# A change to a kernel

A Trainium2 kernel in raw Bass. Each change is traced through the code before it is run; then its result is given, and at the end why.

## The inputs

From the reference program:

~~~python
D_MODEL = 1024
BATCH = 1
SEQ = 512
DEPTH = 2
CHUNK = 64
Q_BLOCK = 128
RMS_EPS = 1e-6
ROPE_THETA = 500000.0
MLA_ROPE_THETA = 10000.0
MACARON_WEIGHT = 0.5
N_MOD = 9
D_FF = 2816
FOX_HEADS = 8
FOX_HD = 64
FOX_GATE_BIAS = 3.0
DSA_HEADS = 8
DSA_HD = 64
DSA_ROT = DSA_HD // 4
IDX_HEADS = 4
IDX_HD = 64
IDX_ROT = IDX_HD // 4
DSA_TOPK_MAX = 256
MLA_HEADS = 8
MLA_NOPE = 128
MLA_ROPE = 64
MLA_V = 128
MLA_Q_LORA = 384
MLA_KV_LORA = 256
MLA_DOWN = MLA_Q_LORA + MLA_KV_LORA + MLA_ROPE
HYB_SIZES = (FOX_HEADS * FOX_HD, FOX_HEADS * FOX_HD, FOX_HEADS * FOX_HD, FOX_HEADS,
             DSA_HEADS * DSA_HD, DSA_HEADS * DSA_HD, DSA_HEADS * DSA_HD,
             IDX_HEADS * IDX_HD, IDX_HEADS, IDX_HD)
HYB_IN = sum(HYB_SIZES)
HYB_OUT = FOX_HEADS * FOX_HD + DSA_HEADS * DSA_HD
N_EVEN = (DEPTH + 1) // 2
N_ODD = DEPTH // 2
D_FF_2 = 4 * D_MODEL
EPS = 1e-6
NEG_BIG = -1e30
M_HEADS = 4
M_DIM = D_MODEL // 16
M_WIDTH = M_HEADS * M_DIM
M_CONV = 4
M_CHUNK = 128
def setup_inputs(seed=0):
    out = dict(first_inputs(seed))
    for name, value in second_inputs(seed + 1).items():
        if name != "x":
            out[name + "_2"] = value
    return out
def setup_inputs(seed=0):
    import zlib
    import numpy as np
    out = dict(_drawn_inputs(seed))
    spreads = {}
    factors = {'norm_g': 5.083,
     'fox_b_f': 3.504,
     'mla_q_norm': 8.0,
     'mla_kv_norm': 8.0,
     'mlstm_norm_g_2': 8.0,
     'diff_q_norm_g_2': 7.515,
     'diff_k_norm_g_2': 7.57,
     'diff_subln_g_2': 4.37,
     'hgrn_lb_param_2': 3.283,
     'hgrn_norm_g_2': 8.0}
    for name, (base, spread) in spreads.items():
        noise = np.random.default_rng([zlib.crc32(name.encode()), seed]).standard_normal(out[name].shape)
        drawn = base * np.exp(spread * noise) if base else spread * noise
        out[name] = __import__('jax').numpy.asarray(drawn.astype(out[name].dtype))
    for name, factor in factors.items():
        out[name] = (out[name] * factor).astype(out[name].dtype)
    return out
~~~

## The kernel

This version passes the check below. Parts that the changes do not touch are left out, as marked.

~~~python
import math
from contextlib import ExitStack
import numpy as np
import concourse.bass as bass
from concourse import mybir
F32 = mybir.dt.float32
F32R = mybir.dt.float32r
I32 = mybir.dt.int32
U32 = mybir.dt.uint32
ALU = mybir.AluOpType
ACT = mybir.ActivationFunctionType
AX = mybir.AxisListType
# ... lines 13 to 16 left out
DC = D // P
# ... lines 18 to 23 left out
TOPK = 128
NEG = -1e30
LOWEST = -3e38
RMS_EPS = 1e-6
FOX_H = 8
DSA_H = 8
IDX_H = 4
MLA_H = 8
DIFF_H = 4
RING = 4
SLAB = 16 * P
UP0 = 8
DIRECT = (0, 4)
ANGLES = (26, 27, 24, 23)
FIRST = 6
N_ADA = DEPTH * N_MOD * D // 256
CONSTS = [("ones", P), ("eps", 1), ("invf16", 1), ("invf64", 1), ("ident", P), ("blk64", P), ("rot16", P),
          ("rot64", P), ("causal", T), ("chunk", T), ("sel4", 2 * P)]
EARLY = 2 * P + 3
CONSTS2 = [("tri", P), ("levels", 8 * P), ("diff_cos", T), ("diff_sin", T), ("lam", DEPTH * 4 * 64)]
def _offsets(table):
    off, n = {}, 0
    for name, width in table:
        off[name] = (n, width)
        n += width
    return off, n
COFF, NCONST = _offsets(CONSTS)
COFF2, NCONST2 = _offsets(CONSTS2)
SMALL = [("norm_g", DEPTH * 3 * DC), ("final_g", DC), ("norm1", DEPTH * DC), ("norm2", DEPTH * DC),
         ("q_norm", 3), ("kv_norm", 2), ("conv", DEPTH * 4 * 4), ("mnorm", DEPTH),
         ("qn", DEPTH), ("kn", DEPTH), ("subln", DEPTH), ("lb", DEPTH * 2), ("hnorm", DEPTH),
         ("cond", DC), ("foxb", 1), ("gateb", DEPTH * 2)]
SOFF, NSMALL = _offsets(SMALL)
def slab_loop(eng, n, body, chains=(), unroll=RING, peel=None):
    peel = n % unroll if peel is None else min(peel, n)
    for r in range(peel):
        body(r, 0)
    turns = (n - peel) // unroll
    done = peel
    if turns >= 2:
        for ch, per in chains:
            ch.enter(per * unroll)
        with eng.Fori(0, turns) as it:
            for ch, _ in chains:
                ch.it = it
            for u in range(unroll):
                body(peel + u, it)
        for ch, _ in chains:
            ch.leave(turns)
        done += turns * unroll
    for r in range(done, n):
        body(r, 0)
class Chain:
    def __init__(self, eng, sem):
        self.eng, self.sem, self.n = eng, sem, 0
        self.it, self.per, self.base = None, 0, 0
    def enter(self, per):
        self.base, self.per = self.n, per
    def leave(self, turns):
        assert self.n - self.base == self.per, (self.n - self.base, self.per)
        self.n = self.base + self.per * turns
        self.it = None
    def __call__(self, ins):
        self.n += 1
        ins.then_inc(self.sem, 1)
        self.eng.wait_ge(self.sem, self.n if self.it is None else self.it * self.per + self.n)
class Place:
    def __init__(self, eng, sems):
        self.eng, self.sems = eng, sems
        self.slab = self.group = self.ada = 0
        self.cut = 0
# ... lines 95 to 101 stand in the diff
        self.seen[name] = self.seen.get(name, 0) + n
        self.eng.wait_ge(self.sems(name), self.seen[name])
    def passed(self, name, n=1):
        self.seen[name] = self.seen.get(name, 0) + n
    def groups_taken(self):
        if self.group:
            self.eng.wait_ge(self.sems("lin_taken0"), (self.group + 1) // 2)
        if self.group > 1:
            self.eng.wait_ge(self.sems("lin_taken1"), self.group // 2)
    def chunk_final(self, c, per):
        g = self.group - DC // per + c // per
        if self.group:
            self.eng.wait_ge(self.sems(f"lin_taken{g % 2}"), g // 2 + 1)
class Fresh:
    def __init__(self, high, first, late=0):
        self.high, self.first, self.late = high, first, late
def at(value, it, per):
    return value if isinstance(it, int) else it * per + value
HYB_ORDER = (8, 9, 4, 5, 6, 7, 0, 1, 2, 3)
IN_ORDER = (10, 3, 4, 5, 6, 8, 7, 0, 1, 9, 2)
FQ, FK, DQ, DK, IQ, IK, GT, FV, DV = 0, 4, 8, 12, 16, 18, 19, 20, 24
CQ, CKV, KR, QN, QR, KN, MV = 0, 3, 5, 6, 14, 18, 26
XQ, XK, XO, AQ, AK, HQ, HF, HG, GI, GF, XV, AV, HV, SP = 0, 2, 4, 6, 10, 14, 16, 18, 20, 21, 22, 24, 28, 30
def build(nc, x, small, consts, consts2, pos, adab, w, out):
    with ExitStack() as ctx:
        sems = {}
        def s(name):
            if name not in sems:
                sems[name] = ctx.enter_context(nc.semaphore(name))
            return sems[name]
        place = {}
        def sb(name, shape, dt=F32):
            place[name] = -(-place.get("end", nc.sbuf_base) // 32) * 32
            place["end"] = place[name] + 4 * int(np.prod(shape[1:]))
            assert place["end"] <= nc.sbuf_usable_end, (name, place["end"], nc.sbuf_usable_end)
            return nc.alloc_sbuf_tensor_at(name, shape, dt, offset=place[name])
        def over(name, shape, base, chunk=0):
            return nc.alloc_sbuf_tensor_at(name, shape, F32R, offset=place[base] + 4 * T * chunk)
        h = sb("h", [P, DC, T])
        u = sb("u", [P, DC, T])
        big = sb("big", [P, 32, T])
        wk = sb("wk", [P, 6, T])
        tabs = sb("tabs", [P, 4, T])
        ring = sb("ring", [P, RING, SLAB])
        S = sb("S", [P, 2, T])
        E = sb("E", [P, 4, T])
        ET = sb("ET", [P, 2, T])
        ada_in = sb("ada_in", [P, 2, DC * 256])
        ada_acc = sb("ada_acc", [P, 256])
        cst = sb("cst", [P, NCONST])
        sm = sb("sm", [P, NSMALL])
        mod = sb("mod", [P, N_ADA * 2])
        modb = sb("modb", [P, N_ADA * 2])
        gain = sb("gain", [P, DC])
        gate = sb("gate", [P, DC])
        tmp = sb("tmp", [P, 2, 2 * T])
        rt = sb("rt", [P, T])
        rstd = sb("rstd", [P, T])
        sq = sb("sq", [P, 2, T])
        st = sb("st", [P, 64])
        stat = sb("stat", [P, 4, 4])
        csil = sb("csil", [P, DC])
        tokw = sb("tokw", [P, 4 * NB])
        quads = sb("quads", [P, 32])
        ada_cols = sb("ada_cols", [P, 14 * 8])
        u_lo = over("u_lo", [P, DC, T], "u")
        Z = nc.alloc_sbuf_tensor_at("Z", [P, 4, T], F32, offset=place["rt"])
        u_hi1 = over("u_hi1", [P, DC, T], "big", 28)
        u_hi2 = over("u_hi2", [P, DC, T], "wk")
        kv_high = over("kv_high", [P, 2, T], "wk", 4)
        w_lo = over("w_lo", [P, RING, SLAB], "ring")
# ... lines 173 to 178 left out
        LP = [ctx.enter_context(nc.psum_tensor(f"LP{i}", [P, 2, T], F32)) for i in range(2)]
# ... lines 180 to 216 left out
        R = tabs[:, 3, :]
# ... lines 218 to 236 left out
        def sp_(name, a=0, n=1):
            return sm[:, SOFF[name][0] + a:SOFF[name][0] + a + n]
# ... lines 239 to 248 left out
        def ffn_order(up, down, ada, more=0):
            return [(up + "a", FC // 2, DC * 256, ada, 1), (down + "a", DC, FC // 2 * P, more, 1),
                    (up + "b", FC // 2, DC * 256, ada, 1), (down + "b", DC, FC // 2 * P, 0, 1)]
# ... lines 252 to 261 left out
        WIDTH = {name: (n, width, ada) for name, n, width, ada, _ in ORDER}
# ... lines 263 to 285 left out
            return w_hi[:, q % 2, 0:width]
        def mixed_high(name, c):
            if name == "hybo":
                return big_r[:, FQ + c if c < 4 else DQ + c - 4, :]
            return big_r[:, QN + c if name == "mlao" else AV + c, :]
        def beside(pl, name):
            n, _, ada = WIDTH[name]
            return min(ada, N_ADA - (UP0 + 1) - pl.ada) if ada else 0
        def ada_batch(pl):
            first, end = pl.cols, UP0 + pl.ada + (UP0 + 1 + pl.ada == N_ADA)
            pl.cols = end
            return first, end - first
        def peeled(pl, name, n, n_ada):
            if name in SLAB_ORDER:
                return n
            return 4 if pl.slab == 0 or name in ("up0a", "up1a") else n_ada if 0 < n_ada < n else None
        SLAB_ORDER = {"hyb": HYB_ORDER, "in0": IN_ORDER, "in1": IN_ORDER}
        def ada_home(a):
            if a < FIRST:
                return big[:, 4 * a:4 * a + 4, :].rearrange("p a b -> p (a b)")
            return ada_in[:, a % 2, :]
        def first_ada(eng, a):
            if a < FIRST:
                eng.wait_ge(s(f"ada_first{a}"), 16)
            else:
                eng.wait_ge(s(f"ada_in{a % 2}"), 16)
            return ada_home(a)
        block = ctx.enter_context(nc.Block())
        @block.sync
        def _(sp):
            pl = Place(sp, s)
            def load_ada(a, it):
                if a < FIRST:
                    sp.dma_start(ada_home(a), w["ada"][a]).then_inc(s(f"ada_first{a}"), 16)
                    return
                if a >= FIRST + 2:
                    sp.wait_ge(s("ada_summed"), at(a - 1, it, RING))
                src = w["ada"][a] if isinstance(it, int) else w["ada"][it * RING + a]
                sp.dma_start(ada_in[:, a % 2, :], src).then_inc(s(f"ada_in{a % 2}"), 16)
            def load_first(slab):
                name, _, width, _, _ = ORDER[0]
                sp.dma_start(ring[:, slab, 0:width], w[name][slab]).then_inc(s(f"w_in{slab}"), 16)
            sp.dma_start(sm[:, :], small).then_inc(s("small_in"), 16)
            load_ada(0, 0)
            load_ada(1, 0)
            sp.dma_start(cst[:, 0:EARLY], consts[:, 0:EARLY]).then_inc(s("early_in"), 16)
            load_ada(2, 0)
            load_ada(3, 0)
            sp.dma_start(h[:, :, :], x).then_inc(s("x_in"), 16)
            load_ada(4, 0)
            load_ada(5, 0)
            load_ada(6, 0)
            load_first(0)
            load_ada(7, 0)
            sp.dma_start(modb[:, :], adab).then_inc(s("bias_in"), 16)
            load_first(1)
            sp.dma_start(posi, pos).then_inc(s("pos_in"), 16)
            load_first(2)
            sp.dma_start(cst[:, EARLY:], consts[:, EARLY:]).then_inc(s("const_in"), 16)
            load_first(3)
            load_ada(UP0, 0)
            consts2_at = "gu11a"
            for name, n, width, _, _ in ORDER:
                n_ada = beside(pl, name)
                if name == consts2_at:
                    sp.wait_ge(s("ada_summed"), N_ADA)
                    sp.dma_start(cst2[:, 0:NCONST2], consts2).then_inc(s("const2_in"), 16)
                def load(k, it):
                    slab = pl.slab + k
                    if slab >= RING:
                        sp.wait_ge(s("lin_done"), at(slab - RING + 1, it, RING))
# ... lines 357 to 365 stand in the diff
                g = GROUPS - DC + c
                sp.wait_ge(s(f"lin_taken{g % 2}"), g // 2 + 1)
                sp.dma_start(out[:, c:c + 1, :], h[:, c:c + 1, :]).then_inc(s("out_stored"), 16)
            sp.wait_ge(s("out_stored"), 16 * DC)
        @block.tensor
        def _(pe):
            pl = Place(pe, s)
            def mm(o, lhsT, rhs, start=True, stop=True):
                return pe.matmul(o, lhsT=lhsT, rhs=rhs, start=start, stop=stop)
            def ada_columns(a, n):
                pe.wait_ge(s("ada_summed"), a + n)
                cols = ada_cols[:, 0:8 * n].rearrange("p (i j) -> p i j", j=4)
                for j in range(4):
                    last = mm(XB[3][32 * j:32 * j + 32, 0:2 * n], quads[:, :], cols[:, :, j])
                last.then_inc(s("ada_col"), 1)
            def linear(name, kind, src, after=None, fresh=None, amid=None):
                n, width, _ = WIDTH[name]
                n_ada = beside(pl, name)
                cut = name in CUT
                def products(o, c, n_c, a, b):
                    passes = ((a[0], b[0]), (a[0], b[1]), (a[1], b[0])) if cut else ((a, b),)
                    for i, (x_, y_) in enumerate(passes):
                        last = mm(o, x_, y_, start=c == 0 and i == 0, stop=c == n_c - 1 and i == len(passes) - 1)
                    return last
                def body(k, it):
                    slab, group = pl.slab + k, pl.group + k
                    slot, p = slab % RING, group % 2
                    if group >= 2:
                        pe.wait_ge(s(f"lin_taken{p}"), at(group // 2, it, RING // 2))
                    if cut:
                        if BESIDE[pl.cut + k]:
                            pe.wait_ge(s("wo_cut"), wo_cuts(pl.cut + k))
                        else:
                            pe.wait_ge(s("w_cut"), at(normal_cuts(pl.cut + k), it, RING))
                        high, rest = w_high(pl.cut + k, width), w_lo[:, slot, 0:width]
                    else:
                        pe.wait_ge(s(f"w_in{slot}"), at(16 * (slab // RING + 1), it, 16))
                    r = ring[:, slot, 0:width]
                    def weights(cols):
                        return (high[:, cols], rest[:, cols]) if cut else r[:, cols]
                    def tokens_of(c, b):
                        return tuple(x_[:, blk(b)] for x_ in src(c)) if cut else src(c)[:, blk(b)]
                    if kind == "down":
                        for c in range(width // P):
                            last = products(LP[p][:, 0, :], c, width // P, weights(blk(c)), src(c))
                    elif kind == "fm" and k == 0 and fresh is not None:
                        n_c = width // 256
                        def cols(c, f):
                            return slice(c * 256 + f * P, c * 256 + f * P + P)
                        for c in range(n_c):
                            pe.wait_ge(s("u_high"), fresh.first + c + 1)
                            for f in range(2):
                                mm(LP[p][:, f, :], high[:, cols(c, f)], fresh.high[:, c, :], start=c == 0, stop=False)
                                mm(LP[p][:, f, :], rest[:, cols(c, f)], fresh.high[:, c, :], start=False, stop=False)
                        if fresh.late:
                            total_sum(fresh.late)
                        for c in range(n_c):
                            pe.wait_ge(s("u_ready"), fresh.first + c + 1)
                            for f in range(2):
                                last = mm(LP[p][:, f, :], high[:, cols(c, f)], u_lo[:, c, :], start=False,
                                          stop=c == n_c - 1)
                    elif kind == "fm":
                        for c in range(width // 256):
                            for f in range(2):
                                last = products(LP[p][:, f, :], c, width // 256,
                                                weights(slice(c * 256 + f * P, c * 256 + f * P + P)), src(c))
                            if amid and c == width // 512 - 1:
                                amid(k)
                    else:
                        for b in range(NB):
                            for c in range(width // 256):
# ... lines 437 to 443 left out
                slab_loop(pe, n, body, peel=peeled(pl, name, n, n_ada))
                pl.slab += n
                pl.group += n
                pl.ada += n_ada
                if n_ada and kind == "fm":
# ... lines 449 to 507 left out
            def late_norm(twice=False):
                fresh = Fresh(u_hi2, pl.ur, 2 if twice else 1)
# ... lines 510 to 604 left out
            for a in range(UP0):
                o = XB[3][:, 2 * a:2 * a + 2]
                if a == UP0 - 1:
# ... lines 608 to 784 left out
            for l in range(DEPTH):
                src, fresh = late_norm(twice=l == 0)
# ... lines 787 to 978 left out
                def out_products(k, chunks):
# ... lines 980 to 988 left out
                    for c in chunks:
                        u_high, u_rest = src(c)
                        for f in range(2):
                            o, cols = LP[p][:, f, :], slice(c * 256 + f * P, c * 256 + f * P + P)
                            mm(o, high[:, cols], u_high, start=c == 2, stop=False)
                            mm(o, rest[:, cols], u_high, start=False, stop=False)
                            last = mm(o, high[:, cols], u_rest, start=False, stop=c == 1)
# ... lines 996 to 1030 left out
        def _(act):
# ... lines 1032 to 1052 left out
            def layer(name, take=None, last=False, behind=None):
# ... lines 1054 to 1060 left out
                slab_loop(act, n - 2, body, peel=n if name in SLAB_ORDER else None)
# ... lines 1062 to 1080 left out
            def late_chunk(c, gains, twice):
# ... lines 1082 to 1085 left out
                if twice:
                    if c >= 3:
                        act.wait_ge(s("second_added"), c - 2)
                    f(square_home(c, True, True), h[:, c, :], ACT.Square, scale=sp_("final_g", c)).then_inc(s("seconds"), 1)
            def final_chunk(k):
                if k < DC - 2:
# ... lines 1092 to 1096 left out
                    late_chunk(k, gain, True)
            def late_rms(gains, per=1, cut_at=(7,), twice=False):
                act.wait_ge(s("total_ready"), pl.seen.get("total_ready", 0))
                for c in range(DC - 2 if twice else 0, DC):
                    for j, chunk in enumerate(cut_at):
                        if chunk == c:
                            high(pl.cut + j)
                    pl.chunk_final(c, per)
                    late_chunk(c, gains, twice)
                pl.passed("sq_added", DC - 3 if per == 2 else DC - 2)
                for q in range(len(cut_at), 2):
                    high(pl.cut + q)
                pl.got("total_ready")
                if pl.norm:
                    act.wait_ge(s("rstd_ready"), pl.norm)
                f(rt4, XB[1][:, 0:NB], ACT.Sqrt, scale=1.0 / D, bias=cc("eps")).then_inc(s("rt_ready"), 1)
                pl.norm += 1
                if twice:
                    pl.got("second_mean")
                    f(mean4, mean4, ACT.Sqrt, bias=cc("eps")).then_inc(s("second_root"), 1)
            def hrms(per=1, cut_at=(7,)):
                if pl.norm:
                    act.wait_ge(s("total_ready"), pl.seen.get("total_ready", 0))
                for c in range(DC):
                    for j, chunk in enumerate(cut_at):
# ... lines 1122 to 1129 left out
                if DC in cut_at:
# ... lines 1131 to 1137 left out
            def ffn(l, j, up, down, per=1):
                cut_at = (4, 6) if per == 2 else (DC,) if up == "gu00" else (7,)
                hrms(per, cut_at)
                for q in range(len(cut_at), 2):
# ... lines 1142 to 1229 left out
            f(csil[:, :], sp_("cond", 0, DC), ACT.Silu).then_inc(s("cond_ready"), 1)
# ... lines 1231 to 1241 left out
                if k == 3:
                    pl.got("gate_abs")
                    f(hyb_row(2), hyb_row(2), ACT.Exp, scale=-1.0).then_inc(s("scalar_chain"), 1)
                    pl.got("scalar_chain")
                    f(hyb_row(2), hyb_row(2), ACT.Ln, bias=1.0).then_inc(s("gate_ln"), 1)
                if k >= 6:
                    index_relus(2 * (k - 6))
                if k == 9:
                    take_gates(0, [XB[1], XB[2]])
            def take_gates(first, banks):
                for i, bank in enumerate(banks):
                    act.wait_ge(s("cum_spread"), first + i + 1)
                    f(cum_tile(first + i), bank[:, :], ACT.Copy).then_inc(s("cum_taken"), 1)
            def values_beside(k, it):
                if k < 2:
                    index_relus(8 + 2 * k)
                if k == 0:
                    take_gates(2, [XB[1], XB[2]])
            layer("hyb", gates_and_index)
            layer("hybv", values_beside, last=True)
            def cut_output(name, c):
                pl.got("o_taken")
                high_mixed(name, c)
            def behind_heads(n):
                if n % NB == 3 and n >= 7 and n < 32:
                    cut_output("hybo", n // NB - 1)
                if n in (20, 21, 22, 24):
                    high_quarter(pl.cut, (20, 21, 22, 24).index(n))
                if n in (25, 26, 28, 29):
                    high_quarter(pl.cut + 1, (25, 26, 28, 29).index(n))
            duo_attention((FOX_H + DSA_H) // 2, lambda n: take_gates(4 + n, [LP[0][:, 1, :]]) if n < 4 else None,
                          behind_heads)
            cut_output("hybo", 7)
            layer("hybo", last=True)
            ffn(0, 2, "gu01", "dn01", 2)
            ffn(1, 0, "gu10", "dn10")
            hrms()
            high(pl.cut + 1)
            high_input(u_hi1, (N_MOD + 3 * 1) * DC)
            first = pl.group
            def latent_square(k, it):
                act.wait_ge(s("lin_done"), pl.slab + k + 1)
                if k < 2:
                    o, n = Z[:, 2 * k:2 * k + 2, :], 2
                else:
                    o, n = latent_squares(4).unsqueeze(1), 1
                f(o, LP[(first + k) % 2][:, 0:n, :], ACT.Square).then_inc(s("latent_squared"), 1)
            def round_latents(k):
                act.wait_ge(s(f"lin_taken{(first + k) % 2}"), (first + k) // 2 + 1)
                for c in ((0, 1), (2, 3), (4,))[k]:
                    f(latent_high(c), big[:, c, :], ACT.Copy).then_inc(s("latent_high"), 1)
            def latent_roots(k, it):
                if k < 2:
                    pl.got("latent_summed")
                    f(latent_root(k), XB[3][:, 4 * k:4 * k + NB], ACT.Sqrt, scale=1.0 / (384, 256)[k], bias=cc("eps"))\
                        .then_inc(s("latent_root"), 1)
                if k == 0:
                    round_latents(2)
            layer("mlad", latent_square, behind=lambda k: round_latents(k) if k < 2 else None)
            layer("mlaq", latent_roots)
            layer("mlak")
            layer("mlav", last=True)
            def beside_heads(n):
                if n % NB == 3 and NB < n < 8 * NB:
                    cut_output("mlao", n // NB - 1)
                if n in (9, 10, 13, 14):
                    high_quarter(pl.cut, (9, 10, 13, 14).index(n))
                if n in (17, 18, 21, 22):
                    high_quarter(pl.cut + 1, (17, 18, 21, 22).index(n))
            attention(MLA_H, 192.0 ** -0.5, P, beside=beside_heads)
            cut_output("mlao", 7)
# ... lines 1313 to 1319 stand in the diff
                    act.wait_ge(s(f"lin_taken{g % 2}"), g // 2 + 1)
                def squares_of(k, it):
                    if 1 <= k < 5:
                        act.wait_ge(s("lin_done"), pl.slab + k + 1)
                        c = 22 + 2 * ((k - 1) % 2)
                        f(big[:, c:c + 2, :], LP[(first + k) % 2][:, :, :], ACT.Square).then_inc(s("qk_squared"), 1)
                def qk_root(i):
                    pl.got("qk_means")
                    f(qk_rows(i), qk_rows(i), ACT.Sqrt, scale=1.0 / P, bias=cc("eps")[0:8, :])\
                        .then_inc(s("qk_root"), 1)
                def level_exp(step):
                    pl.got("x_ready")
                    z = Z[:, 2 * (step % 2):2 * (step % 2) + 2, :]
                    f(z, z, ACT.Exp).then_inc(s("ex_ready"), 1)
                def conv_silu(c):
                    pl.got("conv_raw")
                    f(big[:, XQ + c, :], big[:, 24 + c % 2, :], ACT.Silu).then_inc(s("conv_silu"), 1)
                def in_place(c, fn):
                    return f(big[:, c:c + 2, :], big[:, c:c + 2, :], fn)
                def behind_slab(k):
                    if k == 0:
                        pl.got("gate_abs")
                        f(gate_row(4), gate_row(4), ACT.Exp, scale=-1.0).then_inc(s("scalar_chain"), 1)
                        pl.got("scalar_chain")
                        f(gate_row(4), gate_row(4), ACT.Ln, bias=1.0).then_inc(s("gate_ln"), 1)
                    if k == 1:
                        pl.got("em_log")
                        f(gate_row(0), gate_row(0), ACT.Exp, scale=-1.0).then_inc(s("em_rows"), 1)
                    if k == 2:
                        qk_root(0)
                    if k == 4:
                        qk_root(1)
                    if k == 5:
                        slab_taken(k)
                        f(big[:, SP:SP + 2, :], big[:, HF:HF + 2, :], ACT.Sigmoid, scale=-1.0).then_inc(s("scalar_chain"), 1)
                        pl.got("scalar_chain")
                        in_place(HF, ACT.Sigmoid).then_inc(s("h_sig"), 1)
                        pl.got("h_f")
                        f(big[:, 22:24, :], big[:, HF:HF + 2, :], ACT.Ln).then_inc(s("h_lnf"), 1)
                    if k == 6:
                        slab_taken(k)
                        in_place(HQ, ACT.Silu).then_inc(s("h_q"), 1)
                    if k >= 6:
                        level_exp(k - 5)
                    if k >= 8:
                        conv_silu(k - 8)
                    if k == 9:
                        slab_taken(k)
                        in_place(HG, ACT.Silu).then_inc(s("h_g"), 1)
                    if k == 10:
                        slab_taken(k)
                        in_place(XO, ACT.Sigmoid).then_inc(s("o_sigmoid"), 1)
                def behind_values(k):
                    if k < 4:
                        level_exp(k + 6)
                    if k == 0:
                        conv_silu(3)
                layer(f"in{l}", squares_of, behind=behind_slab)
                layer(f"inv{l}", last=True, behind=behind_values)
                u0, o0 = l * 2 * NB, 4 + 4 + 8 + 4 * l
                def square_head(g, home):
                    act.wait_ge(s("o_taken"), o0 + g + 1)
                    f(home, u[:, 2 + g, :], ACT.Square).then_inc(s("mix_squared"), 1)
                def memory_exp(n):
                    cp, b = memory_step(n)
                    pl.got("g_diag")
                    if n >= 2:
                        act.wait_ge(s("ms_ready"), u0 + n - 1)
                    for j in range(2):
                        hh = 2 * cp + j
                        f(E[:, 2 * (n % 2) + j, 0:T - b * P], Z[:, hh, b * P:T], ACT.Exp,
# ... lines 1391 to 1437 left out
                late_rms(sp_("norm2", l * DC, DC), 2, (4, 6))
# ... lines 1439 to 1448 left out
        def _(gp):
# ... lines 1450 to 1455 left out
            def layer(name, take=None, last=False, behind=None):
# ... lines 1457 to 1463 left out
                slab_loop(gp, n - 2, body, peel=n if name in SLAB_ORDER else None)
# ... lines 1465 to 1486 left out
            def late_square(c, twice):
# ... lines 1488 to 1491 left out
                if twice:
# ... lines 1493 to 1496 left out
            def late_squares(cut_at=(7,), twice=False):
                for c in range(DC - 2 if twice else 1, DC):
                    if c == DC - 1:
                        gp.nop().then_inc(s("squares_summed"), 1)
                        if twice:
                            gp.nop().then_inc(s("seconds_summed"), 1)
                    for j, chunk in enumerate(cut_at):
                        if chunk == c:
                            rest(pl.cut + j)
                    if c == DC - 1:
                        break
                    late_square(c, twice)
                pl.passed("h_squared", DC)
                for q in range(len(cut_at), 2):
                    rest(pl.cut + q)
            def squares(cut_at=(7,)):
                h0 = pl.seen.get("h_squared", 0)
                for c in range(1, DC):
                    if c == DC - 1:
                        gp.nop().then_inc(s("squares_summed"), 1)
                    for j, chunk in enumerate(cut_at):
                        if chunk == c:
                            rest(pl.cut + j)
                    if c == DC - 1:
                        break
                    gp.wait_ge(s("h_squared"), h0 + c + 1)
                    gp.tensor_tensor(sqa, sqa, sq[:, c % 2, :], ALU.add).then_inc(s("sq_added"), 1)
                    pl.got("sq_added")
                pl.passed("h_squared", DC)
            def weights_only():
                rest(pl.cut)
                rest(pl.cut + 1)
                pl.passed("h_squared", DC)
                pl.passed("sq_added", DC - 3)
            def first_input(cut_at=(7,)):
                squares(cut_at)
                for q in range(len(cut_at), 2):
                    rest(pl.cut + q)
            def ffn(up, down, cut=first_input):
                cut()
                for part in "ab":
                    layer(up + part, low_hidden(FC // 2, 1))
                    layer(down + part, last=part == "b", behind=final_square if down + part == "dn11b" else None)
            def final_square(k):
                if 1 <= k < DC - 2:
                    late_square(k, True)
            def turn(chunks, t, home=S):
                for i, c in enumerate(chunks):
                    k = pl.rope + i
                    if k >= 2:
                        gp.wait_ge(s("rope_done"), k - 1)
                    gp.wait_ge(s("rot_done"), k + 1)
                    gp.tensor_tensor(home[:, k % 2, :], big[:, c, :], t, ALU.mult).then_inc(s("rope_cos"), 1)
                pl.rope += len(chunks)
            ffn("gu00", "dn00")
            first_input()
            def rope(k, it):
                if k == 2:
                    turn((IQ, IQ + 1), tabs[:, 1, :], big[:, 22:24, :])
                if k == 3:
                    turn((IK,), tabs[:, 1, :], big[:, 22:24, :])
                if 4 <= k < 8:
                    turn((DQ + 2 * k - 8, DQ + 2 * k - 7), tabs[:, 1, :], big[:, 22:24, :])
            layer("hyb", rope)
            layer("hybv", last=True)
            layer("hybo", last=True)
            ffn("gu01", "dn01", weights_only)
            ffn("gu10", "dn10")
            first_input()
            def latent_rests(k):
                for c in ((0, 1), (2, 3), (4,))[k]:
                    pl.got("latent_high")
                    gp.tensor_tensor(big_r[:, c, :], big[:, c, :], latent_high(c).bitcast(F32), ALU.subtract)\
                        .then_inc(s("latent_cut"), 1)
            def key_turn(k):
                if k == 2:
                    turn((KR,), tabs[:, 3, :], wk[:, 2:4, :])
            def query_turns(k):
                if k % 2 == 0:
                    turn((QR + k, QR + k + 1), tabs[:, 3, :], wk[:, 2:4, :])
            layer("mlad", behind=latent_rests)
            layer("mlaq", behind=key_turn)
            layer("mlak", behind=query_turns)
            layer("mlav", last=True)
            layer("mlao", last=True)
# ... lines 1582 to 1588 stand in the diff
                    z, kk, q = (t.rearrange("p c (j i b) -> p (c j) i b", i=2, b=b) for t in
                                (Z[:, p:p + 2, :], big[:, SP:SP + 2, :], big[:, HQ:HQ + 2, :]))
                    gp.tensor_tensor(z[:, :, 0, :], z[:, :, 0, :], kk[:, :, 0, :], ALU.mult)
                    gp.tensor_tensor(z[:, :, 1, :], z[:, :, 1, :], q[:, :, 1, :], ALU.mult)\
                        .then_inc(s("z_ready"), 1)
                def behind_slab(k):
                    if 1 <= k < 5:
                        turn((AQ + 2 * k - 2, AQ + 2 * k - 1), cc("diff_cos"), Z)
                    if k >= 6:
                        level_inputs(k - 5)
                layer(f"in{l}", behind=behind_slab)
                layer(f"inv{l}", last=True, behind=lambda k: level_inputs(k + 6))
                layer(f"wo{l}", last=True)
                weights_only()
                for part in "ab":
                    layer(f"up{l}{part}", low_hidden(16, 2))
                    layer(f"down{l}{part}", last=part == "b")
        @block.vector
        def _(dve):
            pl = Place(dve, s)
            link = Chain(dve, s("vector_chain"))
            tt, ts, stt = dve.tensor_tensor, dve.tensor_scalar, dve.scalar_tensor_tensor
            def ada_acc_(a, it, amid=None, slot=0):
                by_dve = [b for b in range(UP0) if b not in DIRECT]
                if a < UP0:
                    wv, done = first_ada(dve, a), "ada_acc"
                else:
                    dve.wait_ge(s(f"ada_in{a % 2}"), at(16 * (a // 2 - FIRST // 2 + 1), it, 16 * RING // 2))
                    wv, done = ada_in[:, a % 2, :], "ada_summed"
                part = XB[2][:, 0:256]
                if 1 < a <= UP0:
                    dve.wait_ge(s("ada_acc"), sum(b < a for b in by_dve))
                elif a > UP0:
                    dve.wait_ge(s("ada_summed"), at(a, it, RING))
                link(ts(part, wv[:, 0:256], csil[:, 0:1], None, ALU.mult))
                for c in range(1, DC):
                    if c == DC - 1 and 1 < a < UP0:
                        dve.wait_ge(s("ada_summed"), max(b for b in by_dve if b < a) + 1)
                    if amid and c == DC // 2:
                        amid()
                    ins = stt(ada_acc[:, :] if c == DC - 1 and a < UP0 else part, wv[:, c * 256:(c + 1) * 256],
                              csil[:, c:c + 1], part, ALU.mult, ALU.add)
                    if c < DC - 1 or a >= UP0:
                        link(ins)
                if a >= UP0:
                    turned = XB[2][:, 256:512]
                    link(dve.transpose(turned, part))
                    o = ada_cols[:, dyn(ada_cols, slot, it, 8, 8)]
                    ins = dve.tensor_reduce(o, turned.rearrange("p (j t) -> p j t", t=32), AX.X, ALU.add)
                ins.then_inc(s(done), 1)
            def ada_take(a, n):
                pl.got("ada_col")
                cols = slice(2 * a, 2 * (a + n))
                tt(mod[:, cols], XB[3][:, 0:2 * n], modb[:, cols], ALU.add).then_inc(s("ada_done"), n)
                if a + n < N_ADA:
                    dve.wait_ge(s("ada_summed"), a + n + 1)
                    link(dve.tensor_copy(ada_cols[:, 0:8], ada_cols[:, 8 * n:8 * n + 8]))
            def take(name, body, before=None):
                n = WIDTH[name][0]
                n_ada = beside(pl, name)
                def one(k, it):
                    if before:
                        before(k)
                    dve.wait_ge(s("lin_done"), at(pl.slab + k + 1, it, RING))
                    body(k, it, (pl.group + k) % 2)
                    if n_ada == n or k < n_ada:
                        ada_acc_(UP0 + 1 + pl.ada + k, it, slot=pl.slot + k)
                slab_loop(dve, n, one, chains=[(link, DC + 1)] if n_ada == n else (),
                          peel=peeled(pl, name, n, n_ada))
                pl.cut += n if name in CUT else 0
                pl.slab += n
                pl.group += n
                pl.ada += n_ada
                pl.slot += n_ada
                if n_ada and n == FC // 2:
# ... lines 1664 to 1714 left out
            def late_input(gains, twice=False):
# ... lines 1716 to 1723 left out
                if twice:
# ... lines 1725 to 1740 left out
            def mod_in(l, j):
                ada_ready(min(N_ADA, ((l * N_MOD + 3 * j + 2) * DC) // 2))
                link(stt(gain[:, :], mod_vec(l, 3 * j + 1), 1.0, sp_("norm_g", (l * 3 + j) * DC, DC),
                         ALU.add, ALU.mult))
                scale_in(u, gain, u_hi1, (l * N_MOD + 3 * j) * DC, rooted=l == 0 and j == 0)
# ... lines 1746 to 1781 left out
            def second_block_constants():
                dve.wait_ge(s("const2_in"), 16)
                tt(gain[:, :], sp_("final_g", 0, DC), sp_("norm1", 0, DC), ALU.mult).then_inc(s("gain_ready"), 1)
# ... lines 1785 to 1791 left out
                lb = sp_("lb", 0, 4)
# ... lines 1793 to 1817 left out
            def ffn(l, j, up, down):
                mod_in(l, j)
                if up == "gu00":
# ... lines 1821 to 1823 left out
                    ada_acc_(UP0, 0)
# ... lines 1825 to 1972 left out
            for a in range(UP0):
# ... lines 1974 to 1977 left out
            dve.wait_ge(s("ada_summed"), UP0)
            tt(mod[:, 0:2 * UP0], XB[3][:, 0:2 * UP0], modb[:, 0:2 * UP0], ALU.add).then_inc(s("ada_done"), UP0)
# ... lines 1980 to 1983 left out
            def gates_high():
                r8, g = slice(0, 8), pl.group + 1
                dve.wait_ge(s(f"lin_taken{g % 2}"), g // 2 + 1)
                link(ts(hyb_row(0), big[r8, GT, :], sp_("foxb")[r8, :], None, ALU.add))
# ... lines 1988 to 2084 left out
            def latents(k, it, p):
                pl.got("latent_squared")
                for i, (c, g) in enumerate((((0, sp_("q_norm", 0)), (1, sp_("q_norm", 1))),
                                            ((2, sp_("q_norm", 2)), (3, sp_("kv_norm", 0))),
                                            ((4, sp_("kv_norm", 1)), (KR, 1.0)))[k]):
# ... lines 2090 to 2137 left out
            for l in range(DEPTH):
                init = 0.8 - 0.6 * math.exp(-0.3 * l)
                late_input(sp_("norm1", l * DC, DC) if l else gain, twice=l == 0)
                r4 = slice(0, 4)
                def gates_begin():
                    g = pl.group
                    dve.wait_ge(s(f"lin_taken{g % 2}"), g // 2 + 1)
                    link(ts(gate_row(3), gate_row(1), sp_("gateb", 2 * l + 1)[r4, :], None, ALU.add))
                    link(ts(gate_row(2), gate_row(3), 0.0, None, ALU.min))
                    stt(gate_row(4), gate_row(3), -1.0, gate_row(3), ALU.mult, ALU.max).then_inc(s("gate_abs"), 1)
                    link(ts(gate_row(0), gate_row(0), sp_("gateb", 2 * l)[r4, :], None, ALU.add))
# ... lines 2149 to 2207 left out
                def conv(c):
# ... lines 2209 to 2211 left out
                    tap = [sp_("conv", (l * 4 + c) * 4 + i) for i in range(4)]
# ... lines 2213 to 2218 left out
                def in_taken(k, it, p):
                    c = 2 * IN_ORDER[k]
                    if 1 <= k < 5:
                        pl.got("qk_squared")
                        gains, sign = (sp_("qn", l), 1.0) if k < 3 else (sp_("kn", l), -0.125)
# ... lines 2224 to 2227 left out
                    if k == 0:
                        gates_begin()
                        for i in range(DC) if l == 0 else ():
                            stt(h[:, i, :], h[:, i, :], sp_("final_g", i), XB[3][:, :], ALU.mult, ALU.mult)
# ... lines 2232 to 2316 left out
                link(ts(st[:, 52:53], sp_("subln", l), 1.0 - init, None, ALU.mult))
                pl.got("h_g")
                pl.got("o_sigmoid")
                def mix_scale(i):
                    pl.got("mix_spread")
                    gains = st[:, 52:53] if i < DIFF_H else sp_("hnorm", l)
# ... lines 2323 to 2352 left out
                link(stt(u[:, 0:2, :], XBS[:, 0:2, :], sp_("mnorm", l), big[:, XO:XO + 2, :], ALU.mult, ALU.mult))
# ... lines 2354 to 2365 left out
                late_input(sp_("norm2", l * DC, DC))
# ... lines 2367 to 2445 left out
def kernel(**inp):
# ... lines 2447 to 2455 left out
    put("norm1", _columns(a["norm1_g_2"]))
# ... lines 2457 to 2470 left out
    W = {"ada": np.concatenate([_fm(a["ada_w"][l]) for l in range(DEPTH)])}
# ... lines 2472 to 2524 left out
~~~

## The check

Each version is built for the chip and then run in the instruction-level simulator with its race detector on. The run must end, and the outputs must be finite and agree with the reference within bounds. A version can fail by a data race, a semaphore race, a deadlock, NaN or inf, wrong values, a read of memory that it has not written, or a refusal by the build. The simulator fills memory that was never written with NaN and refuses most reads of bytes that still belong to an earlier tile. The race detector takes semaphore waits and drains, with what follows from them, as order. Queue order serves between TensorE's matmuls and transposes, except in the row-tile case below; on another engine it does not order a compute instruction's write after an earlier compute instruction's read, whatever the distance. It also counts as data races, when nothing orders them, two engines on one PSUM bank and 32-partition quadrant, reads included; two matmuls from different row tiles of one tiling mode into one bank and quadrant; and two Pool instructions in which different Q7 cores both read or both write the same 16 partitions, the cores being counted from each operand's start partition. A wait on an engine's compute instruction covers its earlier compute instructions. Most reads of SBUF or PSUM bytes last written under another tensor's name are refused, padding included.

## Change 1, to the kernel above

~~~diff
--- before.py
+++ after.py
@@ -95,7 +95,7 @@
         self.low = 0
         self.norm = self.sq = self.silu = self.tu = self.ur = 0
         self.rope = self.unit = self.prob = self.head = self.duo = self.slot = 0
-        self.cols = UP0
+        self.cols, self.owed = UP0, False
         self.wo = False
         self.seen = {}
     def got(self, name, n=1):
@@ -357,9 +357,12 @@
                         src = w[name][SLAB_ORDER[name][k] if name in SLAB_ORDER else k] if isinstance(it, int) \
                             else w[name][it * RING + k]
                         sp.dma_start(ring[:, slab % RING, 0:width], src).then_inc(s(f"w_in{slab % RING}"), 16)
-                    if n_ada == n or k < n_ada:
-                        load_ada(UP0 + 1 + pl.ada + k, it)
-                slab_loop(sp, n, load, peel=peeled(pl, name, n, n_ada))
+                    if k == 0 and pl.owed:
+                        load_ada(UP0 + pl.ada, 0)
+                    if k and (n_ada == n or k <= n_ada):
+                        load_ada(UP0 + pl.ada + k, it)
+                slab_loop(sp, n, load, peel=n if 0 < n_ada < n else peeled(pl, name, n, n_ada))
+                pl.owed = n_ada == n
                 pl.slab += n
                 pl.ada += n_ada
             for c in range(DC):
@@ -1313,7 +1316,7 @@
             layer("mlao", last=True)
             ffn(1, 2, "gu11", "dn11", 2)
             for l in range(DEPTH):
-                late_rms(sp_("norm1", l * DC, DC) if l else gain, twice=l == 0)
+                late_rms(sp_("norm1", l * DC, DC) if l else gain, cut_at=(7,) if l else (6,), twice=l == 0)
                 first = pl.group
                 def slab_taken(k):
                     g = first + k
@@ -1582,7 +1585,7 @@
             ffn("gu11", "dn11", weights_only)
             gp.wait_ge(s("const2_in"), 16)
             for l in range(DEPTH):
-                late_squares(twice=l == 0)
+                late_squares(cut_at=(7,) if l else (6,), twice=l == 0)
                 def level_inputs(step):
                     pl.got("ex_ready")
                     b, p = 1 << (step - 1), 2 * (step % 2)
~~~

### Trace

1. The hunks in order.
- `Place` gains `owed = False`.
- The SP `load` body issues the ada load one slab later: `UP0 + pl.ada + k` for k >= 1, and an owed one at k == 0. It touches `ada_in[:, a % 2, :]`, `ada_in0/1` and the wait on `ada_summed`. The peel becomes n where `0 < n_ada < n`, and `pl.owed = n_ada == n`.
- ACT `late_rms` and Pool `late_squares` move the first weight cut of the l == 0 call from chunk 7 to chunk 6.

2. Which ada numbers are wanted? `N_ADA` = 2\*9\*1024/256 = 72. Numbers 0 to 8 are loaded up front, leaving 63. `FC // 2` is 11 slabs, and each down half has `DC` = 8. DVE's chain `if n_ada == n` shows that layers with an ada in every slab are expected. The ORDER values are left out. The `ada_cols` size of 14 slots is 1 carried + 2 + 11, which fits ada = 11 and more = 2 for gu00. `mod_in(0, 2)` wants 32 columns before gu01, and 9 + 24 = 33 meets that. These values are inferred for gu00, but two separate numbers agree on them.

3. First layer, gu00a: slab 0, n = n_ada = 11, peel 4. The 7 remaining slabs give one turn, so all are emitted straight. k = 0 loads none; k = 1..10 load 9..18. `owed` becomes True. DVE slab k uses ada 9 + k, so slab 10 needs 19, which is still owed.

4. dn00a: pl.ada = 11, n_ada = 2, n = 8. The peel is now n, so the body runs straight. k = 0 loads 8 + 11 = 19; k = 1, 2 load 20 and 21. `owed` becomes False. The numbers are complete with no repeats.

5. Could delaying a load deadlock? DVE slab 10 of gu00a waits for ada 19. SP issues it after the slab load of dn00a k = 0 (slab 11), which waits `lin_done` >= 8, and after `ada_summed` >= 18. Ada 17 is summed at DVE slab 8, earlier than slab 10. Neither wait needs ada 19, so there is no cycle.

6. gu00b: pl.ada = 13, n_ada = 11. `peeled` returns None, so the peel is 11 % 4 = 3, then two turns. k = 1, 2 load 22 and 23. The loop bodies k = 3..6 load 24..27 on trip 0 and 28..31 on trip 1. The wait `at(a - 1, it, RING)` is 23 for a = 24 and 27 for a = 28, as slot reuse demands. DVE uses 22..32, so 32 is owed and `owed` is True. `k == 0` falls in the peel here, so it cannot repeat.

7. dn00b: `ffn_order` prints this entry as `(down + "b", DC, FC // 2 * P, 0, 1)`, so n_ada = 0 and n = 8. Is the owed load outside the loop? The new peel expression tests `0 < n_ada < n`, false at 0, so it falls to `peeled`. The name is not in `SLAB_ORDER`, pl.slab is not 0, the name is not up0a, and n_ada = 0 gives None. `slab_loop` then takes peel = 8 % 4 = 0, turns = 2, and enters `eng.Fori(0, 2)` calling `body(0, it)`.

8. Within that loop the Python test `k == 0 and pl.owed` is true once at build time. It emits `load_ada(UP0 + pl.ada, 0)`, a = 8 + 24 = 32, inside the hardware loop. The literal 0 for `it` makes the wait fixed, `ada_summed` >= 31, and the source `w["ada"][32]` fixed. The loop runs twice, so ada 32 is copied twice into `ada_in[:, 0, :]`, with 16 on `ada_in0` each time.

9. Values of `ada_in0`: DVE for a = 32 waits 16\*(16 - 3 + 1) = 224. The first copy supplies it. The second takes the count to 240, which is exactly what ada 34 waits for. From there every even ada wait is 16 too low, and DVE may read ada 34 before its copy has landed.

10. Is the second copy ordered behind the first, or behind DVE's reads? Between them SP waits only on `lin_done` and `ada_summed` >= 31, already met. On trip 1, k = 0 waits `lin_done` for pl.slab + 4 - 3, the first slab of dn00b. PE can finish that slab once the hidden values of gu00b exist. DVE runs `body(k, it, ...)` before `ada_acc_`, so those values come before the sum of ada 32. `ada_columns` covers the batch that `ada_batch` ends at UP0 + 24 = 32, so it waits for `ada_summed` 32, one short of the 33 that ada 32 gives. Nothing printed makes the second DMA wait for the first DMA's semaphore or for DVE's reads.

11. The Trainium skill's DMA page says two DMAs through the same engine or queue are not ordered, only the completion semaphore orders them, and that two in flight on one semaphore can fill each other's count. So the second write of `ada_in[:, 0, :]` is unordered with the DVE reads of `wv`. The equal bytes do not help, because the detector goes by access.

12. Later places: gu01a to dn01a, gu01b to dn01b and gu10a to dn10a repeat the same pattern with ada 43, 54 and 65. gu10b has n_ada = 63 - 57 = 6, so it is fully peeled and loads 66..71 at k = 1..6; nothing is owed after it.

13. Cut moves: in `late_rms` with twice, c runs 6, 7, so chunk 6 meets `cut_at` and `high(pl.cut)` is called once, then `high(pl.cut + 1)` after. Pool likewise calls `rest(pl.cut)` at c = 6 before `late_square(6, True)`, and `rest(pl.cut + 1)` later. Both counts stay at two. The bodies of `high` and `rest` are left out; no fault shows in the printed lines.

14. Weighing: the owed load within a twice-run loop is met in the first feed-forward layer. Its first consequence is an unordered rewrite of `ada_in` slot 0 against DVE's reads and the first copy. The shared semaphore surplus comes with it and could be reported as a semaphore race, and stale or wrong ada sums would follow. The forecast is a data race.

Verdict before the run: it fails with a data race (chance of passing: 4 in 100).

### Result

The version failed with a data race.

~~~text
RaceCondition: Single-core race (core 0)
WRITE(ada_in_58) without proper synchronization with prior op READ(ada_in_58) which is DVE instruction #403, but this WRITE is only synchronized with DVE instructions through #402. The current op is SDMA packets on HWDGE queue of SP (qSPDynamicHW) engines 0,1,2,3,4,5,6,7,8,9,10,11,12,13,14,15 (#74 on engine 0).
Prior Instruction I-20645 : DVE TensorScalarPtr wait:S[ada_summed]>=R[DVE_tmp_20642] out=[dt.float32@XB_set+1024:[[2048, 128], [1, 256]]] in=[dt.float32@ada_in_58_set:[[4096, 128], [1, 256]], dt.float32@csil_72_set:[[8, 128], [1, 1]]] op0=AluOpType.mult reverse0=False op1=AluOpType.bypass reverse1=False apply_transpose=False is_tensor_scalar_addr=False is_scalar_tensor_tensor=False is_tensor_tensor_scan=False negate_second_output=False  update:S[vector_chain]++1
Current Instruction I-272 :  SP DMACopy wait:S[ada_summed]>=31 out=[dt.float32@ada_in_58_set:[[4096, 128], [1, 2048]]] in=[dt.float32@w_ada_set+8388608:[[2048, 128], [1, 2048]]] queue=qSPDynamicHW mode=Copy oob_is_err=True cce_op=AluOpType.bypass single_packet=False ant_dge_precooked=True  update:S[ada_in0]+=16
~~~

## Trying a fix

Steps 7 to 10 already find this: the owed load sits in the twice-run loop of dn00b. The message's I-272 is that copy, with the fixed wait `ada_summed` >= 31 and source offset 8388608 = 32 * 128 * 2048, so ada 32; the unordered reader is DVE #403.

~~~diff
--- before.py
+++ after.py
@@ -362,5 +362,5 @@
                     if k and (n_ada == n or k <= n_ada):
                         load_ada(UP0 + pl.ada + k, it)
-                slab_loop(sp, n, load, peel=n if 0 < n_ada < n else peeled(pl, name, n, n_ada))
+                slab_loop(sp, n, load, peel=n if n_ada < n and (n_ada or pl.owed) else peeled(pl, name, n, n_ada))
                 pl.owed = n_ada == n
                 pl.slab += n
~~~

With `pl.owed` set, dn00b, dn01a, dn01b and dn10a now peel all 8 slabs on SP, so ada 32, 43, 54 and 65 are copied once and `ada_in0` and `ada_in1` again match the counts DVE waits for. Slab numbers and waits stay the same, since literal `it` gives the same values. The delayed loads need no sum that depends on them. The main risk is the cut moved to chunk 6, whose `high` and `rest` bodies and buffers are left out and which the first fault may have hidden. Chance of passing: 77 in 100.

The patched version passed the check.

The run confirms that the one-line patch cures the fault: ada 32, 43, 54 and 65 are each copied once, and the counts of `ada_in0` and `ada_in1` match their waits. It keeps the whole change and gives up only the hardware loop of SP in `dn00b`, `dn01a`, `dn01b` and `dn10a`. The moved cuts passed with it but were not tested alone, and the patched version was not run on a chip.

## Why change 1 failed

The rule, which comes from the message, is that a rewrite of a buffer must be ordered after every read of it. Before the change, a layer with n_ada = 0 emitted no ada load, and each load emitted in a loop moved with `it`, as did its wait on `ada_summed`.

A chip would be exposed too. The rewritten bytes are equal, but the surplus 16 on `ada_in0` lets the wait for ada 34 pass before its copy lands (not run here).

The trace in hindsight. The trace's forecast was right. Steps 7 and 8 decided it: peel 0, two trips and a fixed load of ada 32. The message confirms step 10's lack of an order against DVE's reads; it does not name the first copy.

Step 9 is false in "every even ada wait is 16 too low". After `dn01b` copies ada 54 twice, as step 12 itself implies, the even waits from ada 56 on are 32 too low.

The semaphore surplus, named as the second fault, is gone from the patched version. Step 2 inferred the left-out ORDER values; the message's source offset supports 24 adas before `dn00b`. Step 13 left the bodies of `high` and `rest` open; the patched version keeps the moved cuts and passes, which settles them for the check only.

To carry over. When a one-off action guarded by a Python test such as `k == 0` is added to a body that may be built inside a hardware loop, compute the peel for every layer where the guard holds, including those with a zero count, and count how often the DMA and its increment execute.
